# A change to a kernel

A Trainium2 kernel in raw Bass. Each change is traced through the code before it is run; then its result is given, and at the end why.

## The inputs

From the reference program:

~~~python
D_MODEL = 1024
BATCH = 1
SEQ = 256
DEPTH = 2
N_HEADS = 16
HEAD_DIM = D_MODEL // N_HEADS
ROPE_THETA = 10000.0
N_MIXERS = 2
DN_ALPHA = (2 * DEPTH) ** 0.25
DN_BETA = (8 * DEPTH) ** -0.25
LN_EPS = 1e-5
NEG = -1e30
FORCE = 1e9
NSA_KV_GROUPS = 4
NSA_HPG = N_HEADS // NSA_KV_GROUPS
NSA_KV_DIM = NSA_KV_GROUPS * HEAD_DIM
NSA_CMP_LEN = 32
NSA_CMP_STRIDE = 16
NSA_CMP_HIDDEN = 256
NSA_SEL_BLOCK = 64
NSA_SEL_TOPN = 16
NSA_WINDOW = 512
NSA_QB = 64
NSA_IN_DIM = D_MODEL + 6 * NSA_KV_DIM + 3 * N_HEADS
MOBA_BLOCK = 256
MOBA_TOPK = 3
MOBA_QB = 16
MOBA_IN_DIM = 3 * D_MODEL
N_EXPERTS = 16
N_GROUPS = 4
EXPERTS_PER_GROUP = N_EXPERTS // N_GROUPS
TOP_K = 2
D_EXPERT = 512
N_NSA_LAYERS = (DEPTH + 1) // 2
N_MOBA_LAYERS = DEPTH // 2
kernel_name = 'nsa_moba_interleaved_grouped_moe_deepnorm'
~~~

The reference program's inputs, by name, type and shape:

~~~text
x: float32 [1, 256, 1024]
nsa_w_in: float32 [1, 1024, 2608]
nsa_w_out: float32 [1, 1024, 1024]
nsa_cmp_k_w1: float32 [1, 2048, 256]
nsa_cmp_k_w2: float32 [1, 256, 64]
nsa_cmp_v_w1: float32 [1, 2048, 256]
nsa_cmp_v_w2: float32 [1, 256, 64]
nsa_cmp_k_pos: float32 [1, 32, 64]
nsa_cmp_v_pos: float32 [1, 32, 64]
moba_w_in: float32 [1, 1024, 3072]
moba_w_out: float32 [1, 1024, 1024]
router_w: float32 [1024, 16]
router_bias: float32 [16]
moe_w_gate: float32 [2, 16, 1024, 512]
moe_w_up: float32 [2, 16, 1024, 512]
moe_w_down: float32 [2, 16, 512, 1024]
ln_g: float32 [2, 2, 1024]
ln_b: float32 [2, 2, 1024]
~~~

## The kernel

This version passes the check below. Parts that the changes do not touch are left out, as marked.

~~~python
from collections import namedtuple
from contextlib import ExitStack
import numpy as np
import concourse.bass as bass
from concourse import mybir
F32 = mybir.dt.float32
F32R = mybir.dt.float32r
BF16 = mybir.dt.bfloat16
I32 = mybir.dt.int32
ALU = mybir.AluOpType
ACT = mybir.ActivationFunctionType
AX = mybir.AxisListType
P = 128
D, S = 1024, 256
T = S // P
KJ = D // P
H, DH = 16, 64
G, HPG = 4, 4
UNIT = 512
# ... lines 20 to 22 left out
CL, CS = 32, 16
NC = (S - CL) // CS + 1
CH = 256
E, EG = 16, 4
# ... lines 27 to 34 left out
CONST = {}
# ... lines 36 to 42 left out
def constants():
    c = np.zeros((P, NCONST), np.float32)
    def put(name, a):
        at, n = CONST[name]
# ... lines 47 to 60 left out
    tiles = lambda a: a.reshape(T, P, -1).transpose(1, 0, 2)
# ... lines 62 to 77 left out
def build(nc, x, consts, w_in0, w_out0, cmp_kw1, cmp_kw2, cmp_vw1, cmp_vw2, cmp_kpos, cmp_vpos,
          w_in1, w_out1, router_w, router_b, w_gate, w_up, w_down, ln_g, ln_b, ln_cols, out):
    ctx = ExitStack()
    with ctx:
        def sb(name, shape, dt=F32):
            return ctx.enter_context(nc.sbuf_tensor(name, shape, dt))
# ... lines 84 to 90 left out
        for n in range(SLOT):
            with ExitStack() as room:
                if n:
                    room.enter_context(nc.sbuf_tensor(f"below_slot{n}", [P, n, KJ * UNIT], F32))
                slot_r.append(room.enter_context(nc.sbuf_tensor(f"slot{n}_r", [P, KJ * UNIT], F32R)))
        ring = sb("ring", [P, SLOT, KJ * UNIT])
        wh = sb("wh", [P, WBUF, UNIT], F32R)
        wl = sb("wl", [P, WBUF, UNIT], F32R)
        cst = sb("cst", [P, NCONST])
        X = sb("X", [P, T, D])
        xh = sb("xh", [P, KJ, S], F32R)
        xl = sb("xl", [P, KJ, S], F32R)
        R2, R2r = sb_twice("R2", [P, T * D])
        R3, R3r = sb_twice("R3", [P, T * D])
        R4, R4r = sb_twice("R4", [P, T * D])
# ... lines 106 to 112 stand in the diff
        cmaskb = sb("cmaskb", [P, T, CS], BF16)
        over = sb("over", [1, 2], I32)
        ps = ctx.enter_context(nc.psum_tensor("ps", [P, 8, 512], F32))
        def const(name):
            at, n = CONST[name]
            return cst[:, at:at + n]
        ident = const("ident")
# ... lines 120 to 137 stand in the diff
        FIRST_HI = [parts(R3r[:, :]) + parts(R4r[:, 0:D]) + parts(R56r[:, 5 * D:6 * D]),
                    parts(R2r[:, :]) + parts(R56r[:, 2 * D:3 * D]) + parts(R56r[:, 5 * D:6 * D])]
        Y = R4[:, :].rearrange("p (a c) -> p a c", a=T)
        yT = R3[:, :].rearrange("p (j t) -> p j t", j=KJ)
        Xp = [v[:, :, :].rearrange("p j t -> p (j t)").rearrange("p (a j c) -> p a j c", a=T, j=KJ) for v in (xh, xl)]
# ... lines 143 to 151 stand in the diff
        raw = R2[:, :].rearrange("p (a g u c) -> p a g u c", a=T, g=2 * G, u=2)
        hg = R4[:, D:D + CH]
        hgT = R4[:, D + 256:D + 384].rearrange("p (k c) -> p k c", k=2)
        w2 = R4[:, D + 512:D + 768].rearrange("p (w k c) -> p w k c", w=2, k=2)
        kcT = R4[:, D + 768:D + 832]
        Pc = R4[:, D:D + 512]
        vblk = R4[:, D + 512:D + 768].rearrange("p (u c) -> p u c", u=2)
        vcols = R3[:, D + 256:D + 768].rearrange("p (k u c) -> p k u c", k=2, u=2)
        PTc = R3[:, D + 256:D + 768].rearrange("p (u t) -> p u t", u=2)
        kca = R3[:, D:D + 64]
        kcb = R3[:, D + 64:D + 128]
        kcr = R3[:, D + 128:D + 256]
# ... lines 164 to 166 left out
        gate_w = wh[:, 0:WBUF:2].rearrange("p b (j k c) -> p b j k c", j=KJ // 2, k=2)
        gate_T = R3[:, D + 768:D + 1024]
        both = R4[:, D + 832:D + 896]
        Y_BANK, LOGITS = [4, 5, 6, 5], [4, 7]
        Pm = wh[:, 0].rearrange("p (a e c) -> p a e c", a=T, e=4)
        GP = R4[:, 3 * FE:4 * FE].rearrange("p (a e c) -> p a e c", a=T, e=4)
        PmT = wl[:, 2].rearrange("p (b a c) -> p b a c", b=2, a=T)
# ... lines 174 to 182 stand in the diff
        half = tiny(T)
        rstd = tiny(T)
        less = tiny(1)
        rb = tiny(E)
        sc = tiny(T * E).rearrange("p (a e) -> p a e", a=T)
        bs = tiny(T * E).rearrange("p (a e) -> p a e", a=T)
        cg = tiny(T * E * EG)
        ch = tiny(E)
        rank = tiny(T * E)
        sel2 = tiny(E)
        gs = tiny(EG)
# ... lines 194 to 210 left out
        cmpw_used = sem("cmpw_used")
        wo_hi, wo_lo = sem("wo_hi"), sem("wo_lo")
        bconst, blank = sem("bconst"), sem("blank")
        out_done = sem("out_done")
        round_over = sem("round_over")
        dve_step, pool_step = sem("dve_step"), sem("pool_step")
        LS = namedtuple("LS", "xt xh xt_sb proj rope_mul roped copied tr tr_copied s_done mx exp coef scaled "
# ... lines 218 to 225 stand in the diff
        c_scored, c_less, c_exp, c_scaled, c_t, c_t_sb = (sem(f"cmp_{n}") for n in "scored less exp scaled t t_sb".split())
        LN = namedtuple("LN", "stats rstd x_ready")
        N = LN(*(sem(f"ln_{n}") for n in LN._fields))
        def ready(k, t, w):
            return 2 * (k * T + t) + w + 1
        RT = namedtuple("RT", "scaled stats y_sb grw xt xt_sb logits fixed score sel pos hot table over xp xl ln_in")
        R = RT(*(sem(f"route_{n}") for n in RT._fields))
        rbase = [RT(*[0] * len(RT._fields)), RT(scaled=1, stats=4, y_sb=4, grw=1, xt=4, xt_sb=4, logits=T, fixed=T, score=T, sel=T, pos=T, hot=1, table=1, over=1,
                                               xp=2 * T, xl=2 * T, ln_in=32)]
# ... lines 235 to 272 left out
        def wait_consumed(eng, what):
# ... lines 274 to 279 left out
            elif n in OUT:
                l, w = divmod(OUT.index(n), 2)
                eng.wait_ge(L.mix, base[l].mix + T + w + 1)
            elif n in U0:
                l = U0.index(n)
                eng.wait_ge(L.proj, base[l].proj + T)
# ... lines 286 to 291 left out
        def wait_buffer(eng, c):
# ... lines 293 to 295 left out
            if c == GATES:
                eng.wait_ge(L.proj, 11)
                return
            l, v, j = (0, c // KJ, c % KJ) if c < GATES else (1, (c - GATES - 1) // KJ, (c - GATES - 1) % KJ)
            if j == KJ - 1:
                eng.wait_ge(L.proj, base[l].proj + 2 * (v + 2))
            else:
                eng.wait_ge(w_used, (4 * l + v) * (KJ - 1) + j + 1)
        def ropes(l, n):
# ... lines 305 to 319 stand in the diff
            n = sum(WO_AT[:m])
            return [(n, WO[n])] if l == 0 and WO_AT[m] else []
        block = ctx.enter_context(nc.Block())
        @block.sync
        def _(sp):
            def unit_src(u):
                if u < 5:
                    return w_in0[:, NSA_COLS[u]:NSA_COLS[u] + UNIT]
                if u < 7:
                    return w_out0[:, (u - 5) * UNIT:(u - 4) * UNIT]
# ... lines 330 to 332 left out
            def slot_free(what):
                if BEFORE[AT[what]]:
                    wait_consumed(sp, BEFORE[AT[what]])
                elif SLOT_OF[AT[what]] == SLOT:
                    l = what[1] // (6 * PAIRS)
                    sp.wait_ge(L.mix, base[l].mix + 2 * T)
# ... lines 339 to 376 left out
            def load_ln(k, signal):
                l, s = k // 2, k % 2
                sp.dma_start(lnw[:, 0], ln_g[l, s:s + 1].to_broadcast([P, D])).then_inc(signal, 16)
                sp.dma_start(lnw[:, 1], ln_b[l, s:s + 1].to_broadcast([P, D])).then_inc(signal, 16)
# ... lines 381 to 411 left out
            for l in range(2):
# ... lines 413 to 419 left out
                sp.wait_ge(L.pt, B.pt + ITEMS[l])
# ... lines 421 to 438 left out
            sp.dma_start(out[P:S, 0:UNIT], X[:, 1, 0:UNIT]).then_inc(out_done, 16)
            sp.wait_ge(L.scaled, base[1].scaled + ITEMS[1] + 1)
            sp.dma_start(out[P:S, UNIT:D], X[:, 1, UNIT:D]).then_inc(out_done, 16)
            sp.wait_ge(out_done, 48)
        def bc(ap, axis, n):
            ap = ap.unsqueeze(axis)
            shape = list(ap.shape)
            shape[axis] = n
            return ap.to_broadcast(shape)
        V = [R4[:, 0:D].rearrange("p (a c) -> p a c", a=T), R4[:, :].rearrange("p (a c) -> p a c", a=T)]
        kT = R3[:, :].rearrange("p (j t) -> p j t", t=S)
        @block.tensor
        def _(pe):
            mm, tp = nc.tensor.matmul, nc.tensor.transpose
            def transpose_tile(a, signal, bank, wait):
# ... lines 454 to 462 left out
            def project(l, i):
                B = base[l]
                n = 2 * i
                if n >= 4:
                    if ropes(l, n - 3):
                        pe.wait_ge(L.rope_mul, B.rope_mul + ropes(l, n - 3))
                    if copies(l, n - 3):
                        pe.wait_ge(L.copied, B.copied + copies(l, n - 3))
                for j in range(KJ):
                    c = chunk(U0[l] + i, j)
                    pe.wait_ge(w_lo, c + 1)
                    for a in range(T):
                        to, tok = ps[:, (n + a) % 4, :], slice(a * P, (a + 1) * P)
# ... lines 476 to 478 left out
                        if j == KJ - 1:
                            last.then_inc(L.proj, 1)
                    if j < KJ - 1:
                        last.then_inc(w_used, 1)
            def project_first(l):
                B = base[l]
                for a in range(T):
                    for j in range(KJ):
                        if j % 4 == 0:
                            pe.wait_ge(L.xt_sb, B.xt_sb + 2 * a + j // 4 + 1)
                        if a == 0:
                            pe.wait_ge(first_lo, KJ * l + j + 1)
                        to, tok = ps[:, a, :], slice(a * P, (a + 1) * P)
# ... lines 492 to 494 left out
                        if j == KJ - 1:
                            last.then_inc(L.proj, 1)
                        if a == 0 and j == (6, 4)[l]:
                            transpose_x(l, 1)
            def transpose_x(l, a):
                transpose_tile(a, L.xt, 2 * a, (lambda w: pe.wait_ge(x_in[a], 16)) if l == 0 else
                               (lambda w: pe.wait_ge(N.x_ready, ready(1, a, w))))
            def transpose_roped(l, r):
                B = base[l]
                pe.wait_ge(L.roped, B.roped + r + 1)
                if r >= 2:
                    pe.wait_ge(L.tr_copied, B.tr_copied + r - 1)
                elif l == 0:
                    pe.wait_ge(stat_done, 4)
                narrow = l == 0 and r < 4
                for b in range(2 if narrow else 4):
                    st = stage[r % 2]
                    last = tp(ps[:, 4 + r % 2, b * P:(b + 1) * P], st[:, b * P:(b + 1) * P], ident)
# ... lines 513 to 519 stand in the diff
                    pe.wait_ge(bconst, 3)
# ... lines 521 to 571 stand in the diff
                pe.wait_ge(v_blocks, 1)
                for a in range(2):
                    mm(ps[:, 6 + a, 0:T * P], identb[:, :], bc(cmaskb[:, :, :], 2, H // 2), start=True, stop=False,
                       skip_group_check=True)
                for t in range(T):
                    for jq in range(H // 2):
                        for a in range(2):
                            h, g = slice(64 * a, 64 * a + 64), 2 * (jq // 4) + a
                            at = t * P + jq * CS
                            last = mm(ps[:, 6 + a, at:at + CS], qT[h, jq, t * P:(t + 1) * P], kcT[h, g * CS:(g + 1) * CS],
                                      start=False, stop=True, skip_group_check=True)
                last.then_inc(c_scored, 1)
            def compressed_probs_transposed():
                pe.wait_ge(c_scaled, 1)
                for u in range(2):
                    for t in range(T):
                        at = (t * 2 + u) * P
                        last = tp(ps[:, 7, u * S + t * P:u * S + (t + 1) * P], Pc[:, at:at + P], ident)
                last.then_inc(c_t, 1)
            def attention(l):
                n = ITEMS[l]
                for m in range(n + 3):
                    if m < n:
                        scores(l, m)
                    elif m < n + T:
                        pe.wait_ge(L.exp, base[l].exp + m - 1)
# ... lines 598 to 609 left out
            def mix_out(l, a, w, js):
# ... lines 611 to 614 left out
                for j in js:
                    if a == 0 and w == 0:
                        pe.wait_ge(L.ot_sb, B.ot_sb + j + 1)
                    if a == 0 and j >= pieces and (j == pieces or j % 4 == 0):
                        pe.wait_ge(*landing(("unit", u), j // 4))
                    to, tok = ps[:, 2 * a + w, :], slice(a * P, (a + 1) * P)
# ... lines 621 to 627 left out
                if j == KJ - 1:
                    last.then_inc(L.mix, 1)
# ... lines 630 to 632 left out
            def transpose_y(l, a, w):
# ... lines 634 to 637 left out
                last.then_inc(R.xt, 1)
            def logits(l, a, w):
                pe.wait_ge(R.xt_sb, rbase[l].xt_sb + (2 if a == 0 else 3 + w))
# ... lines 641 to 649 left out
            def count_before(a):
                before, ones = const("before"), const("ones")
                to = ps[:, LOGITS[a], 3 * E:4 * E]
# ... lines 653 to 657 left out
                for b in range(T):
                    last = mm(ps[0:1, 7, 4 * E:5 * E], ones[:, 0:1], sel[:, b], start=False, stop=(b == T - 1),
                              skip_group_check=True)
# ... lines 661 to 668 left out
            def gather_rows(bank, js, n):
                rows = X[:, 1].rearrange("p (c j) -> p j c", j=KJ)
# ... lines 671 to 704 left out
            def from_hidden(rd, slots, order, second=None):
                for n, (k, w) in enumerate(order):
                    if second and n == 4:
                        for to in second:
                            pe.wait_ge(*landing(to, 1))
                    for e in range(2):
                        at = (2 * k + w) * UNIT
# ... lines 712 to 723 left out
            def experts(l):
# ... lines 725 to 727 left out
                for bank in range(4):
                    gather_rows(bank, (2 * bank, 2 * bank + 1), 4 * SLOTS).then_inc(rd.gathered, 1)
# ... lines 730 to 798 left out
            for l in range(2):
# ... lines 800 to 807 left out
                if l == 0:
                    pe.wait_ge(L.copied, B.copied + 2)
# ... lines 810 to 838 left out
                    pe.wait_ge(L.rope_mul, B.rope_mul + ropes(0, 6))
# ... lines 840 to 860 left out
                    last.then_inc(L.proj, 1)
# ... lines 862 to 864 left out
                    tp(ps[:, 7, 256:320], kcr[0:64, :], ident[0:64, 0:64]).then_inc(kct, 1)
# ... lines 866 to 894 left out
                pe.wait_ge(R.scaled, C.scaled + 1)
# ... lines 896 to 908 left out
        def _(act):
            copy = nc.scalar.copy
            def split_hi(u, j):
# ... lines 912 to 915 left out
                copy(wh[:, c % WBUF], in_slot(("unit", u))[:, j * UNIT:(j + 1) * UNIT]).then_inc(w_hi, 1)
            def tr_copy(l, r):
                B = base[l]
                act.wait_ge(L.tr, B.tr + r + 1)
# ... lines 920 to 927 left out
                copy(dst, ps[:, 4 + r % 2, 0:n * P].rearrange("p (b t) -> p b t", b=n)).then_inc(L.tr_copied, 1)
            def copy_rows(rd, xe, bank, js, n):
                copy(xe[:, js.start:js.stop, 0:n], ps[:, bank, :].rearrange("p (j c) -> p j c", c=n)).then_inc(rd.xa, 1)
# ... lines 931 to 968 left out
            for l in range(2):
                B, C = base[l], rbase[l]
                def x_hi(a, ws=range(2)):
                    for w in ws:
                        n = 2 * a + w
                        act.wait_ge(L.xt, B.xt + n + 1)
                        copy(xh[:, 4 * w:4 * w + 4, a * P:(a + 1) * P], ps[:, n, :].rearrange("p (j t) -> p j t", j=4)
                             ).then_inc(L.xh, 1)
                def first_unit_hi(js=range(KJ)):
                    for j in js:
# ... lines 979 to 984 left out
                        copy(FIRST_HI[l][j], in_slot(("unit", U0[l]))[:, j * UNIT:(j + 1) * UNIT]).then_inc(first_hi, 1)
# ... lines 986 to 994 left out
                if l == 0:
                    for i in range(1, 5):
                        for j in range(KJ):
                            split_hi(i, j)
                            if i == 1 and j in (1, 3):
                                n = j // 2
                                act.wait_ge(L.proj, B.proj + n + 1)
                                copy(raw[:, n], bc(ps[:, n, :].rearrange("p (g c) -> p g c", g=2 * G), 2, 2)).then_inc(L.copied, 1)
# ... lines 1003 to 1005 left out
                            if i in (2, 3) and j in (4, 7):
                                n = 2 * (i - 1) + j // 7
                                act.wait_ge(L.proj, B.proj + n + 1)
                                act.wait_ge(L.rope_mul, n - 1)
                                c = 256 * (n // 2 - 1)
                                copy(V[0][:, n % 2, c:c + 256], ps[:, n % 4, 256:512]).then_inc(L.copied, 1)
# ... lines 1012 to 1015 left out
                    copy(gate_w[:, :, :, 0, 0:3 * H], wgt.rearrange("p (b j) c -> p b j c", b=2)).then_inc(w_hi, 1)
# ... lines 1017 to 1019 left out
                    copy(hgT, ps[:, 7, 0:2 * P].rearrange("p (k c) -> p k c", k=2)[:, :, 0:64]).then_inc(hgt_sb, 1)
                    for k in range(2):
                        copy(vcols[:, k].rearrange("p u (i c) -> p u i c", i=4),
                             bc(ps[:, 7, k * P + 64:(k + 1) * P].rearrange("p (u c) -> p u c", u=2), 2, 4)).then_inc(hgt_sb, 1)
                    act.wait_ge(gates_t, 1)
                    copy(gate_T, ps[:, 2, 0:S]).then_inc(gates_t_sb, 1)
                    act.wait_ge(L.proj, B.proj + 11)
                    nc.scalar.activation(gates, ps[:, 2, S:S + 128].rearrange("p (a h) -> p a h", a=T)[:, :, 0:3 * H],
                                         ACT.Sigmoid).then_inc(L.copied, 1)
# ... lines 1029 to 1031 left out
                    copy(kcT, ps[:, 7, 256:320]).then_inc(kct_sb, 1)
                else:
                    def values(c):
                        act.wait_ge(L.proj, B.proj + 9 + c)
                        copy(V[1][:, c % 2, (c // 2) * UNIT:(c // 2 + 1) * UNIT], ps[:, c % 4, :]).then_inc(L.copied, 1)
                    for i in range(1, 6):
                        for j in range(KJ):
                            split_hi(7 + i, j)
                            if i >= 2 and j in (1, 2):
                                tr_copy(1, 2 * (i - 2) + j - 1)
                            if i == 5 and j in (4, 6):
                                values(j // 2 - 2)
                    values(2)
                    values(3)
# ... lines 1046 to 1061 stand in the diff
                        copy(WO_HI[w][j], in_slot(("unit", OUT[w]))[:, j * UNIT:(j + 1) * UNIT]).then_inc(wo_hi, 1)
                    if l == 0 and m == 1:
                        act.wait_ge(c_less, 1)
                        nc.scalar.activation(Pc, Pc, ACT.Exp).then_inc(c_exp, 1)
                def rows_copy(a, w):
                    if (a, w) == (1, 1):
                        act.wait_ge(L.mix, B.mix + 4)
                    else:
                        act.wait_ge(R.stats, C.stats + 2 * a + w + 1)
                    copy(Y[:, a, w * UNIT:(w + 1) * UNIT], ps[:, 2 * a + w, :]).then_inc(R.y_sb, 1)
                def rows_transposed(a, w):
                    n = 2 * a + w
                    act.wait_ge(R.xt, C.xt + n + 1)
                    copy(yT[:, 4 * w:4 * w + 4, a * P:(a + 1) * P], ps[:, Y_BANK[n], :].rearrange("p (j t) -> p j t", j=4)
                         ).then_inc(R.xt_sb, 1)
                def rows_hi(a, w):
                    c = slice(64 * w, 64 * w + 64)
                    act.wait_ge(N.x_ready, ready(2 * l, a, w))
                    if a == 0 and w == 0:
                        act.wait_ge(L.mix, B.mix + 3)
                    copy(Xp[0][:, a, :, c], X[:, a].rearrange("p (c j) -> p j c", j=KJ)[:, :, c]).then_inc(R.xp, 1)
# ... lines 1083 to 1106 left out
                if l == 1:
                    act.wait_ge(R.scaled, C.scaled + 2)
# ... lines 1109 to 1111 left out
        def _(pool):
            tt = nc.gpsimd.tensor_tensor
            steps = [0]
            def step(ins):
                steps[0] += 1
                ins.then_inc(pool_step, 1)
                pool.wait_ge(pool_step, steps[0])
            def rows_lo(l, t):
                for w in range(2):
                    c = slice(64 * w, 64 * w + 64)
                    pool.wait_ge(R.xp, rbase[l].xp + 2 * t + w + 1)
                    tt(Xp[1][:, t, :, c], X[:, t].rearrange("p (c j) -> p j c", j=KJ)[:, :, c],
                       Xp[0][:, t, :, c], ALU.subtract).then_inc(R.xl, 1)
            def weigh(rd, e0, n):
                return tt(GP[:, :, 0:n], Pm[:, :, 0:n], bc(gate[:, :, e0], 3, SLOTS), ALU.mult).then_inc(rd.gp, 1)
# ... lines 1127 to 1142 left out
            step(nc.gpsimd.memset(half, -0.5))
            for l in range(2):
                B, C = base[l], rbase[l]
                for r in range(8):
                    pool.wait_ge(L.rope_mul, B.rope_mul + r + 1)
                    n = 256 if l == 0 and r < 4 else UNIT
                    tt(stage[r % 2][:, 0:n], stage[r % 2][:, 0:n], rope_b[r % 2][:, 0:n], ALU.add).then_inc(L.roped, 1)
                    if l == 0 and r == 7:
                        pool.wait_ge(kc_rope, 1)
                        n = 64
                        tt(kcr[0:n, :].rearrange("p (u c) -> p u c", u=2), bc(kca[0:n, :], 1, 2), bc(kcb[0:n, :], 1, 2),
# ... lines 1154 to 1160 stand in the diff
                           ALU.subtract).then_inc(wo_lo, 1)
                def first_unit_lo(js):
                    for j in js:
                        pool.wait_ge(first_hi, KJ + j + 1)
                        to = in_slot(("unit", U0[1]))[:, j * UNIT:(j + 1) * UNIT]
                        tt(first_lo_at(1, j), to, FIRST_HI[1][j], ALU.subtract).then_inc(first_lo, 1)
                for k in (2 * l, 2 * l + 1):
                    for t in range(T):
# ... lines 1169 to 1172 left out
                        tt(rstd[:, t:t + 1], ve[:, t:t + 1], half[:, t:t + 1], ALU.pow).then_inc(N.rstd, 1)
# ... lines 1174 to 1188 left out
                else:
                    half_row = slice(UNIT, 2 * UNIT)
                    pool.wait_ge(R.ln_in, C.ln_in + 32)
                    pool.wait_ge(R.y_sb, C.y_sb + 5)
                    step(tt(X[:, 1, half_row], X[:, 1, half_row], lnw[:, 0, half_row], ALU.mult))
                    tt(X[:, 1, half_row], X[:, 1, half_row], lnw[:, 1, half_row], ALU.add).then_inc(L.scaled, 1)
        @block.vector
        def _(dve):
            tt, ts, copy = nc.vector.tensor_tensor, nc.vector.tensor_scalar, nc.vector.tensor_copy
            stt = nc.vector.scalar_tensor_tensor
            steps = [0]
            def step(ins):
                steps[0] += 1
                ins.then_inc(dve_step, 1)
                dve.wait_ge(dve_step, steps[0])
            def mask_copies():
                dve.wait_ge(c_in, 16)
                copy(identb[:, :], ident).then_inc(bconst, 1)
                copy(causalb[:, :], const("causal")).then_inc(bconst, 1)
                copy(cmaskb[:, :, :], const("cmask").rearrange("p (t k) -> p t k", t=T)).then_inc(bconst, 1)
            def split_x(l, a, ws=range(2)):
                for w in ws:
                    n = 2 * a + w
                    dve.wait_ge(L.xh, base[l].xh + n + 1)
                    j, t = slice(4 * w, 4 * w + 4), slice(a * P, (a + 1) * P)
                    tt(xl[:, j, t], ps[:, n, :].rearrange("p (j t) -> p j t", j=4), xh[:, j, t], ALU.subtract).then_inc(L.xt_sb, 1)
            def split_lo(u, j):
                c = chunk(u, j)
                dve.wait_ge(w_hi, c + 1)
                tt(wl[:, c % WBUF], in_slot(("unit", u))[:, j * UNIT:(j + 1) * UNIT], wh[:, c % WBUF], ALU.subtract).then_inc(w_lo, 1)
# ... lines 1219 to 1230 left out
            def rope(l, r):
                B = base[l]
                n = ROPE0[l] + r
                dve.wait_ge(L.proj, B.proj + n + 1)
                if r >= 2:
                    dve.wait_ge(L.tr, B.tr + r - 1)
# ... lines 1237 to 1241 left out
                src, to, to_b = ps[:, n % 4, 0:nh * DH], stage[r % 2][:, 0:nh * DH], rope_b[r % 2][:, 0:nh * DH]
                if l == 0 and nh == 8:
                    src = src.rearrange("p (a i c) -> p a i c", a=2, i=4)
                    to, to_b = (v.rearrange("p (i a c) -> p a i c", a=2, i=4) for v in (to, to_b))
                else:
                    src, to, to_b = (v.rearrange("p (h c) -> p h c", h=nh) for v in (src, to, to_b))
                rope_mul(src, to, to_b, cos, sin).then_inc(L.rope_mul, 1)
            def rope_mul(src, to, to_b, cos, sin):
                def like(v, m):
                    for n in src.shape[1:-1]:
                        v = v.unsqueeze(1)
                    return v.to_broadcast(list(src.shape[:-1]) + [m])
                tt(to, src, like(cos, DH), ALU.mult)
                tt(to_b[..., 0:32], src[..., 32:64], like(sin[:, 0:32], 32), ALU.mult)
                return tt(to_b[..., 32:64], src[..., 0:32], like(sin[:, 32:64], 32), ALU.mult)
# ... lines 1257 to 1264 stand in the diff
                scores_ = ps[:, 6:8, 0:T * P].rearrange("p a (k n) -> p a k n", n=CS)
                pairs = lambda v: v.rearrange("p (k a) -> p a k", a=2)
                step(nc.vector.tensor_reduce(pairs(cmax), scores_, AX.X, ALU.max, negate=True))
                tt(Pc.rearrange("p (k a n) -> p a k n", a=2, n=CS), scores_, bc(pairs(cmax), 3, CS), ALU.add
                   ).then_inc(c_less, 1)
            def compressed_scale():
                dve.wait_ge(c_exp, 1)
                p3 = Pc.rearrange("p (h n) -> p h n", n=CS)
                step(nc.vector.tensor_reduce(csum, p3, AX.X, ALU.add))
                step(nc.vector.reciprocal(csum, csum))
                for t in range(T):
                    c = csum[:, t * H:(t + 1) * H].rearrange("p (u i a) -> p u i a", u=2, a=2)
                    last = tt(c, c, gates[:, t, 0:H].rearrange("p (u a i) -> p u i a", u=2, a=2), ALU.mult)
                step(last)
                tt(p3, p3, bc(csum, 2, CS), ALU.mult).then_inc(c_scaled, 1)
            def compressed_copy():
                dve.wait_ge(c_t, 1)
                copy(PTc, ps[:, 7, :].rearrange("p (u t) -> p u t", u=2)).then_inc(c_t_sb, 1)
            def coefficients(l, m):
                B = base[l]
# ... lines 1285 to 1298 stand in the diff
            def ln_stats(k, t):
                step(nc.vector.bn_aggr(mv[:, t], bst[:, t].rearrange("p w s -> p (w s)")))
                ts(ve[:, t:t + 1], mv[:, t, 1:2], EPS, None, ALU.add).then_inc(N.stats, 1)
            def ln_scale(t, w, bank, to=None):
                c = slice(w * UNIT, (w + 1) * UNIT)
                return stt(X[:, t, c] if to is None else to, ps[:, bank + w, :], mv[:, t, 0:1], lnw[:, 0, c], ALU.subtract, ALU.mult)
            def ln_shift(t, w, source=None):
                c = slice(w * UNIT, (w + 1) * UNIT)
                return stt(X[:, t, c], X[:, t, c] if source is None else source, rstd[:, t:t + 1], lnw[:, 1, c], ALU.mult, ALU.add)
            def layer_norm(k, t, bank, ln_in, ln_n, between=None, copied=None):
# ... lines 1309 to 1311 left out
                dve.wait_ge(ln_in, ln_n)
                for w in range(2):
                    if copied is not None:
                        dve.wait_ge(R.y_sb, copied + w + 1)
                    steps[0] += 1
                    ln_scale(t, w, bank, ps[:, bank + w, :] if k % 2 else None).then_inc(dve_step, 1)
                first = steps[0] - 1
                dve.wait_ge(N.rstd, k * T + t + 1)
                for w in range(2):
                    dve.wait_ge(dve_step, first + w)
                    ln_shift(t, w, ps[:, bank + w, :] if k % 2 else None).then_inc(N.x_ready, 1)
            def last_norm(n, C):
# ... lines 1324 to 1330 left out
                stt(less, mv[:, 1, 0:1], -1.0, rstd[:, 1:2], ALU.mult, ALU.mult).then_inc(R.scaled, 1)
                dve.wait_ge(R.ln_in, C.ln_in + 32)
                first = steps[0]
# ... lines 1334 to 1337 left out
                for m, (t, w) in enumerate(((0, 0), (0, 1), (1, 0))):
                    dve.wait_ge(dve_step, first + m + 1)
# ... lines 1340 to 1346 left out
            def choose(C, a):
# ... lines 1348 to 1356 left out
                stt(groups(sel[:, a]), bc(gsel[:, 0:EG], 2, EG), 0.5, s3, ALU.is_lt, ALU.mult).then_inc(R.sel, 1)
# ... lines 1358 to 1371 left out
            def fix_logits(l, a):
# ... lines 1373 to 1378 left out
                stt(bs[:, a], bs[:, a], rstd[:, a:a + 1], folded[:, E:2 * E], ALU.mult, ALU.subtract).then_inc(R.fixed, 1)
# ... lines 1380 to 1387 left out
            def copy_rows(rd, xe, bank, js, n):
                copy(xe[:, js.start:js.stop, 0:n], ps[:, bank, :].rearrange("p (j c) -> p j c", c=n)).then_inc(rd.xe, 1)
            def hidden(rd):
                by_row = lambda v: v.rearrange("p (c k) -> p k c", k=FJ)
                tt(hid.rearrange("p (k c) -> p k c", k=FJ), by_row(sg), by_row(ps[:, 1, :]), ALU.mult).then_inc(rd.h, 1)
            def copy_hidden(rd):
                copy(hT, ps[:, 0, :].rearrange("p (k c) -> p k c", k=FJ)).then_inc(rd.ht_sb, 1)
# ... lines 1395 to 1398 left out
            def rest_y(rd, w):
                stt(Yp[1][w], ps[:, 2 + w, :], slot_gate, Yp[0][w], ALU.mult, ALU.subtract).then_inc(rd.y_lo, 1)
# ... lines 1401 to 1448 left out
            nc.vector.memset(identb[:, :], 0.0).then_inc(blank, 1)
            nc.vector.memset(causalb[:, :], 0.0).then_inc(blank, 1)
            for l in range(2):
                B, C = base[l], rbase[l]
                if l == 0:
                    split_x(0, 0, (0,))
                    for j in range(KJ):
                        dve.wait_ge(first_hi, j + 1)
                        to = in_slot(("unit", U0[0]))[:, j * UNIT:(j + 1) * UNIT]
                        tt(first_lo_at(0, j), to, FIRST_HI[0][j], ALU.subtract).then_inc(first_lo, 1)
# ... lines 1459 to 1474 left out
                    tt(gate_w[:, :, :, 1, 0:3 * H], wgt.rearrange("p (b j) c -> p b j c", b=2), gate_w[:, :, :, 0, 0:3 * H], ALU.subtract).then_inc(w_lo, 1)
# ... lines 1476 to 1485 left out
                    dve.wait_ge(L.copied, 7)
# ... lines 1487 to 1496 left out
                n = ITEMS[l]
                for m in range(n + 4):
                    if m < n:
                        attention_max(l, m)
                    if 1 <= m <= n:
                        coefficients(l, m - 1)
                    if l == 0 and m == 1:
# ... lines 1504 to 1524 stand in the diff
                layer_norm(2 * l, 0, 0, L.ln_in, B.ln_in + 32, copied=C.y_sb)
                half_stats(1, 0, 2, L.mix, B.mix + 3).then_inc(R.stats, 1)
                fix_logits(l, 0)
                choose(C, 0)
                places(C, 0)
                one_hot_tile(0).then_inc(R.hot, 1)
                step(gate_values(C, 0))
# ... lines 1532 to 1534 left out
                dve.wait_ge(L.ln_in, B.ln_in + 32)
                ln_scale(1, 0, 2)
                ln_scale(1, 1, 2).then_inc(R.scaled, 1)
                fix_logits(l, 1)
                choose(C, 1)
                dve.wait_ge(R.scaled, C.scaled + 1)
# ... lines 1541 to 1591 left out
~~~

## The check

Each version is built for the chip and then run in the instruction-level simulator with its race detector on. The run must end, and the outputs must be finite and agree with the reference within bounds. A version can fail by a data race, a semaphore race, a deadlock, NaN or inf, wrong values, a read of memory that it has not written, or a refusal by the build. The simulator fills memory that was never written with NaN and refuses most reads of bytes that still belong to an earlier tile.

## Change 1, to the kernel above

~~~diff
--- before.py
+++ after.py
@@ -106,7 +106,7 @@
         R56, R56r = sb_twice("R56", [P, 6 * D])
         R5, R6 = R56[:, 0:3 * D], R56[:, 3 * D:6 * D]
         extra = R56[:, 2 * D:6 * D]
-        small = sb("small", [P, 832])
+        small = sb("small", [P, 864])
         rw = sb("rw", [P, KJ, E])
         identb = sb("identb", [P, P], BF16)
         causalb = sb("causalb", [P, P], BF16)
@@ -120,18 +120,20 @@
         used = [0]
         def tiny(n):
             used[0] += n
-            assert used[0] <= 832
+            assert used[0] <= 864
             return small[:, used[0] - n:used[0]]
         qT = R2[:, :].rearrange("p (j t) -> p j t", j=KJ)
         OT = [R6[:, 1536 + j * S:1536 + (j + 1) * S] for j in range(6)] + [R5[:, 2560 + j * S:2560 + (j + 1) * S] for j in range(2)]
-        R5r, R6r = R56r[:, 0:3 * D], R56r[:, 3 * D:6 * D]
-        OT_HI = [R6r[:, 1536 + j * S:1536 + (j + 1) * S] for j in range(6)] + [R5r[:, 2560:2560 + S]]
-        OT_LO = [R2r[:, j * S:(j + 1) * S] for j in range(7)]
+        R6r = R56r[:, 3 * D:6 * D]
+        OT_HI = [R6r[:, 1536 + j * S:1536 + (j + 1) * S] for j in range(5)]
+        OT_LO = [R2r[:, j * S:(j + 1) * S] for j in range(5)]
+        OT2_HI = [R6r[:, 1536 + u * 512:2048 + u * 512] for u in range(2)]
+        OT2_LO = [R2r[:, u * 512:(u + 1) * 512] for u in range(2)]
         flat = [v[:, :, :].rearrange("p j t -> p (j t)").rearrange("p (n c) -> p n c", c=UNIT) for v in (xh, xl)]
         WO_HI = [[flat[0][:, 0], flat[0][:, 1], flat[1][:, 0], flat[1][:, 1], wh[:, 0], flat[0][:, 2], flat[0][:, 3]],
                  [flat[1][:, 2], flat[1][:, 3], wh[:, 1], wh[:, 2], wl[:, 0], wl[:, 1], wl[:, 2]]]
-        PIECED = 7
-        WO_AT = [0] * 2 + [1] * 14
+        PIECED = 5
+        WO_AT = [0] * 2 + [1] * 10
         WO = [(w, j) for w in range(2) for j in range(PIECED)]
         OT2 = [R6[:, 1536 + u * 512:2048 + u * 512] for u in range(3)] + [R5[:, 2560:3072]]
         parts = lambda v: [v[:, n * UNIT:(n + 1) * UNIT] for n in range(v.shape[1] // UNIT)]
@@ -143,9 +145,9 @@
         XeT = [v[:, :].rearrange("p (j c) -> p j c", j=KJ) for v in (R2, R3)]
         stage = [R6[:, n * UNIT:(n + 1) * UNIT] for n in range(2)]
         rope_b = [R6[:, (2 + n) * UNIT:(3 + n) * UNIT] for n in range(2)]
-        P0 = R5[:, 2048:2560]
-        P1 = [R5[:, n * 1024:(n + 1) * 1024] for n in range(2)]
-        PTb = [R6[:, 512 * t:512 + 1024 * t].rearrange("p (a b k c) -> p a b k c", a=2, b=2, k=t + 1) for t in range(T)]
+        PR = [R5[:, n * 1024:(n + 1) * 1024] for n in range(2)]
+        PT = [R6[:, 0:1024].rearrange("p (a x) -> p a x", a=2),
+              R56[:, 2 * D:6 * D].rearrange("p (a x) -> p a x", a=2)[:, :, 0:512]]
         wgt = R5[:, 2048:2432].rearrange("p (j c) -> p j c", j=KJ)
         lnw = R5[:, 0:2 * D].rearrange("p (w c) -> p w c", w=2)
         stat_kv = [R5[:, n * 1024:(n + 1) * 1024].rearrange("p (m g n) -> p m g n", m=CL // 2, g=G) for n in range(2)]
@@ -174,9 +176,9 @@
         Yp = [[wh[:, 1 + w] for w in range(2)], [wl[:, w] for w in range(2)]]
         gates = tiny(T * 3 * H).rearrange("p (a h) -> p a h", a=T)
         posT = tiny(2 * 16).rearrange("p (w m) -> p w m", w=2)
-        sums = tiny(12).rearrange("p (m a b) -> p m a b", m=3, a=2)
-        nmax = tiny(8).rearrange("p (m a b) -> p m a b", m=2, a=2)
-        coef = tiny(12).rearrange("p (m a b) -> p m a b", m=3, a=2)
+        sums = tiny(24).rearrange("p (m a s) -> p m a s", m=3, a=2)
+        nmax = tiny(16).rearrange("p (m a s) -> p m a s", m=2, a=2)
+        coef = tiny(24).rearrange("p (m a s) -> p m a s", m=3, a=2)
         bst = tiny(T * 12).rearrange("p (a h s) -> p a h s", a=T, h=2)
         mv = tiny(T * 2).rearrange("p (a s) -> p a s", a=T)
         ve = tiny(T)
@@ -218,8 +220,8 @@
                               "pt pt_sb pv ot_sb mix ln_in")
         L = LS(*(sem(n) for n in LS._fields))
         base = [LS(*[0] * len(LS._fields)),
-                LS(xt=4, xh=4, xt_sb=4, proj=11, rope_mul=8, roped=8, copied=7, tr=8, tr_copied=8, s_done=16, mx=16, exp=16,
-                   coef=16, scaled=16, pt=16, pt_sb=16, pv=16, ot_sb=8, mix=4, ln_in=32)]
+                LS(xt=4, xh=4, xt_sb=4, proj=11, rope_mul=8, roped=8, copied=7, tr=8, tr_copied=8, s_done=12, mx=12, exp=12,
+                   coef=12, scaled=12, pt=12, pt_sb=12, pv=12, ot_sb=8, mix=4, ln_in=32)]
         gates_t, gates_t_sb = sem("gates_t"), sem("gates_t_sb")
         kcvc_t, stat_done, gelu, hg_t, hgt_sb, w2_done, kc_rope, kc_add, kct, kct_sb, v_blocks = (
             sem(n) for n in "kcvc_t stat_done gelu hg_t hgt_sb w2_done kc_rope kc_add kct kct_sb v_blocks".split())
@@ -305,15 +307,17 @@
             return max(0, min(n + 1 - ROPE0[l], ROPED[l]))
         def copies(l, n):
             return min(n + 1, 6) + (n >= 10) if l == 0 else max(0, n + 1 - 8)
-        ITEMS = [H, H // 2]
+        ITEMS = [12, 6]
+        tile_of = lambda m: min(m % 3, 1)
+        keys = lambda m: (tile_of(m) + 1) * P
+        segs = lambda m: UNIT // keys(m)
         def probs(m):
-            t = m % T
-            return (P1[m // 2 % 2] if t else P0).rearrange("p (a b k) -> p a b k", a=2, b=2)
+            return PR[m % 2].rearrange("p (a s k) -> p a s k", a=2, s=segs(m))
         def heads_of(l, m):
-            u = m // T
-            return [u, u] if l == 0 else [2 * u, 2 * u + 1]
-        def out_of(l, u, b):
-            return ps[:, 6 + u % 2, 0:S] if l == 0 else ps[:, 6 + u % 2, b * S:(b + 1) * S]
+            g, r = divmod(m, 3)
+            many = 2 if l == 0 else 4
+            first, n = (many * g, many) if r == 0 else (many * g + many // 2 * (r - 1), many // 2)
+            return range(first, first + n)
         def wo_lo_at(w, j):
             return slot_r[SLOT_OF[AT[("unit", OUT[w])]]][:, j * UNIT:(j + 1) * UNIT]
         def wo_chunk(l, m):
@@ -513,7 +517,7 @@
                 last.then_inc(L.tr, 1)
             def scores(l, m):
                 B = base[l]
-                t, n = m % T, (m % T + 1) * P
+                t, n, many = tile_of(m), keys(m), segs(m)
                 if m == 0:
                     pe.wait_ge(L.tr_copied, B.tr_copied + 8)
                     pe.wait_ge(L.copied, B.copied + copies(l, LAST[l] - 1))
@@ -521,51 +525,64 @@
                 if m >= 2:
                     pe.wait_ge(L.exp, B.exp + m - 1)
                 half_ = [slice(64 * a, 64 * a + 64) for a in range(2)]
-                to = [ps[:, 2 * t + a, 0:2 * n].rearrange("p (b k) -> p b k", b=2) for a in range(2)]
+                to = [ps[:, 2 * (m % 2) + a, :].rearrange("p (s k) -> p s k", s=many) for a in range(2)]
                 for a in range(2):
-                    mm(to[a][:, :, t * P:n], identb[:, :], bc(causalb[:, :], 1, 2), start=True, stop=False, skip_group_check=True)
-                if l == 0:
-                    jq = m // T
+                    mm(to[a][:, :, t * P:n], identb[:, :], bc(causalb[:, :], 1, many), start=True, stop=False, skip_group_check=True)
+                for i, jq in enumerate(heads_of(l, m)):
                     for a in range(2):
-                        last = mm(to[a], qT[half_[a], jq, t * P:(t + 1) * P], kT[half_[a], jq // 4:jq // 4 + 3:2, 0:n],
-                                  start=False, stop=True, skip_group_check=True)
-                else:
-                    for b, jq in enumerate(heads_of(l, m)):
-                        for a in range(2):
-                            last = mm(to[a][:, b], qT[half_[a], jq, t * P:(t + 1) * P], kT[half_[a], jq, 0:n],
-                                      start=False, stop=True, skip_group_check=True)
+                        if l == 0:
+                            at, k = to[a][:, 2 * i:2 * i + 2], kT[half_[a], jq // 4:jq // 4 + 3:2, 0:n]
+                        else:
+                            at, k = to[a][:, i], kT[half_[a], jq, 0:n]
+                        last = mm(at, qT[half_[a], jq, t * P:(t + 1) * P], k, start=False, stop=True, skip_group_check=True)
                 last.then_inc(L.s_done, 1)
             def transpose_probs(l, m):
                 B = base[l]
                 pe.wait_ge(L.scaled, B.scaled + m + 1)
                 if m >= 1:
                     pe.wait_ge(L.pt_sb, B.pt_sb + m)
-                p = probs(m)
+                p = PR[m % 2].rearrange("p (a x) -> p a x", a=2)
                 for a in range(2):
-                    for b in range(2):
-                        for k in range(m % T + 1):
-                            at = (b * (m % T + 1) + k) * P
-                            last = tp(ps[:, 4 + a, at:at + P], p[:, a, b, k * P:(k + 1) * P], ident)
+                    for x in range(4):
+                        last = tp(ps[:, 4 + a, x * P:(x + 1) * P], p[:, a, x * P:(x + 1) * P], ident)
                 last.then_inc(L.pt, 1)
             def times_v(l, m):
                 B = base[l]
-                u, t = divmod(m, T)
+                g, r = divmod(m, 3)
                 pe.wait_ge(L.pt_sb, B.pt_sb + m + 1)
-                if t == 0 and u >= 2:
-                    pe.wait_ge(L.ot_sb, B.ot_sb + u - 1)
+                if r == 0 and g >= 2 - l:
+                    pe.wait_ge(L.ot_sb, B.ot_sb + (4 if l else 2 * (g - 1)))
                 if m == 0 and l == 0:
                     pe.wait_ge(c_less, 1)
-                for b, jq in enumerate(heads_of(l, m)):
-                    for k in range(t + 1):
-                        for a in range(2):
-                            c = (256 * b + 64 * (2 * (jq // 4) + a)) if l == 0 else 128 * jq + 64 * a
-                            last = mm(out_of(l, u, b)[64 * a:64 * a + 64, t * P:(t + 1) * P], V[l][:, k, c:c + DH],
-                                      PTb[t][:, a, b, k], start=(t == 0 and b == 0), stop=False, skip_group_check=True)
-                if l == 0 and t:
-                    pe.wait_ge(c_t_sb, 1)
-                    rows = slice(32 * (u % 4), 32 * (u % 4) + 32)
-                    last = mm(out_of(0, u, 0), vblk[rows, u // 4, :], PTc[rows, u // 4, :], start=False, stop=True,
-                              skip_group_check=True)
+                pt = PT[m % 2]
+                half_ = [slice(64 * a, 64 * a + 64) for a in range(2)]
+                if l == 0:
+                    jq = 2 * g + max(r - 1, 0)
+                    bank = ps[:, 6 + g % 2, :].rearrange("p (i t) -> p i t", i=2)
+                    value = lambda k, b, a: V[0][:, k, 256 * b + 64 * (2 * (jq // 4) + a):256 * b + 64 * (2 * (jq // 4) + a) + DH]
+                    for b in range(2):
+                        for k in range(min(r, 1) + 1):
+                            for a in range(2):
+                                if r == 0:
+                                    p, at = pt[:, a].rearrange("p (i b c) -> p i b c", i=2, b=2)[:, :, b], bank[half_[a], :, 0:P]
+                                else:
+                                    p, at = pt[:, a, (2 * b + k) * P:(2 * b + k + 1) * P], bank[half_[a], r - 1, P:S]
+                                last = mm(at, value(k, b, a), p, start=(r == 0 and b == 0), stop=False, skip_group_check=True)
+                    if r:
+                        pe.wait_ge(c_t_sb, 1)
+                        rows = slice(32 * (jq % 4), 32 * (jq % 4) + 32)
+                        last = mm(bank[:, r - 1, :], vblk[rows, jq // 4, :], PTc[rows, jq // 4, :], start=False, stop=True,
+                                  skip_group_check=True)
+                else:
+                    for i, jq in enumerate(heads_of(1, m)):
+                        for k in range(min(r, 1) + 1):
+                            for a in range(2):
+                                if r == 0:
+                                    p, at = pt[:, a, i * P:(i + 1) * P], ps[half_[a], 6 + i // 2, i % 2 * S:i % 2 * S + P]
+                                else:
+                                    p, at = pt[:, a, (2 * i + k) * P:(2 * i + k + 1) * P], ps[half_[a], 5 + r, i * S + P:(i + 1) * S]
+                                last = mm(at, V[1][:, k, 128 * jq + 64 * a:128 * jq + 64 * a + DH], p,
+                                          start=(r == 0 and i % 2 == 0), stop=False, skip_group_check=True)
                 last.then_inc(L.pv, 1)
             def compressed_scores():
                 pe.wait_ge(kct_sb, 1)
@@ -1046,16 +1063,14 @@
                 n = ITEMS[l]
                 for m in range(n):
                     act.wait_ge(L.mx, B.mx + m + 1)
-                    if m >= 2 and m % T == 0:
+                    if m >= 2:
                         act.wait_ge(L.pt, B.pt + m - 1)
-                    if m >= 4 and m % T:
-                        act.wait_ge(L.pt, B.pt + m - 3)
-                    k = (m % T + 1) * P
+                    k = keys(m)
                     for a in range(2):
-                        for b in range(2):
-                            last = nc.scalar.activation(probs(m)[:, a, b], ps[:, 2 * (m % T) + a, b * k:(b + 1) * k], ACT.Exp,
-                                                        bias=nmax[:, m % 2, a, b:b + 1],
-                                                        accum_out=sums[:, m % 3, a, b:b + 1])
+                        for x in range(segs(m)):
+                            last = nc.scalar.activation(probs(m)[:, a, x], ps[:, 2 * (m % 2) + a, x * k:(x + 1) * k], ACT.Exp,
+                                                        bias=nmax[:, m % 2, a, x:x + 1],
+                                                        accum_out=sums[:, m % 3, a, x:x + 1])
                     last.then_inc(L.exp, 1)
                     for _, (w, j) in wo_chunk(l, m):
                         act.wait_ge(*landing(("unit", OUT[w]), j // 4))
@@ -1154,7 +1169,7 @@
                            ALU.add).then_inc(kc_add, 1)
                 for m in range(ITEMS[l]):
                     pool.wait_ge(L.coef, B.coef + m + 1)
-                    tt(probs(m), probs(m), bc(coef[:, m % 3], 3, (m % T + 1) * P), ALU.mult).then_inc(L.scaled, 1)
+                    tt(probs(m), probs(m), bc(coef[:, m % 3, :, 0:segs(m)], 3, keys(m)), ALU.mult).then_inc(L.scaled, 1)
                     for n, (w, j) in wo_chunk(l, m):
                         pool.wait_ge(wo_hi, n + 1)
                         tt(wo_lo_at(w, j), in_slot(("unit", OUT[w]))[:, j * UNIT:(j + 1) * UNIT], WO_HI[w][j],
@@ -1257,8 +1272,9 @@
             def attention_max(l, m):
                 B = base[l]
                 dve.wait_ge(L.s_done, B.s_done + m + 1)
-                k = (m % T + 1) * P
-                nc.vector.tensor_reduce(nmax[:, m % 2], ps[:, 2 * (m % T):2 * (m % T) + 2, 0:2 * k].rearrange("p a (b k) -> p a b k", b=2),
+                n = segs(m)
+                nc.vector.tensor_reduce(nmax[:, m % 2, :, 0:n],
+                                        ps[:, 2 * (m % 2):2 * (m % 2) + 2, :].rearrange("p a (s k) -> p a s k", s=n),
                                         AX.X, ALU.max, negate=True).then_inc(L.mx, 1)
             def compressed_less_max():
                 dve.wait_ge(c_scored, 1)
@@ -1285,14 +1301,31 @@
                 dve.wait_ge(L.exp, B.exp + m + 1)
                 if m >= 3:
                     dve.wait_ge(L.scaled, B.scaled + m - 2)
-                c = coef[:, m % 3]
-                last = nc.vector.reciprocal(c, sums[:, m % 3])
+                c = coef[:, m % 3, :, 0:segs(m)]
+                last = nc.vector.reciprocal(c, sums[:, m % 3, :, 0:segs(m)])
                 if l == 0:
                     step(last)
-                    jq, t = divmod(m, T)
-                    g = gates[:, t, H:3 * H].rearrange("p (b u a i) -> p u i a b", b=2, u=2, a=2)
-                    last = tt(c, c, g[:, jq // 4, jq % 4], ALU.mult)
+                    heads = heads_of(0, m)
+                    g = gates[:, tile_of(m), H:3 * H].rearrange("p (b u a i) -> p u a i b", b=2, u=2, a=2)
+                    c4 = c.rearrange("p a (i b) -> p a i b", b=2)
+                    last = tt(c4, c4, g[:, heads[0] // 4, :, heads[0] % 4:heads[0] % 4 + len(heads)], ALU.mult)
                 last.then_inc(L.coef, 1)
+            def collect(l, m):
+                B = base[l]
+                g, r = divmod(m, 3)
+                if r == 0 or (l == 0 and r == 1):
+                    return
+                u, bank = (g, 6 + g % 2) if l == 0 else (2 * g + r - 1, 5 + r)
+                dve.wait_ge(L.pv, B.pv + m + 1)
+                if l == 0 and u < 2:
+                    step(copy(OT2_HI[u], ps[:, bank, :]))
+                    tt(OT2_LO[u], ps[:, bank, :], OT2_HI[u], ALU.subtract).then_inc(L.ot_sb, 2)
+                elif l == 0 and u == 2:
+                    step(copy(OT_HI[4], ps[:, bank, 0:S]))
+                    tt(OT_LO[4], ps[:, bank, 0:S], OT_HI[4], ALU.subtract).then_inc(L.ot_sb, 1)
+                    copy(OT[5], ps[:, bank, S:2 * S]).then_inc(L.ot_sb, 1)
+                else:
+                    copy(OT2[u], ps[:, bank, :]).then_inc(L.ot_sb, 2)
             def half_stats(t, w, bank, signal, n):
                 dve.wait_ge(signal, n)
                 return nc.vector.bn_stats(bst[:, t, w, :], ps[:, bank + w, :])
@@ -1504,21 +1537,13 @@
                         compressed_less_max()
                     if 2 <= m < n + 2:
                         dve.wait_ge(L.pt, B.pt + m - 1)
-                        copy(PTb[m % T].rearrange("p a b k c -> p a (b k c)"), ps[:, 4:6, 0:2 * P * (m % T + 1)]).then_inc(L.pt_sb, 1)
+                        copy(PT[m % 2], ps[:, 4:6, :]).then_inc(L.pt_sb, 1)
                     if l == 0 and m == 2:
                         compressed_scale()
                     if l == 0 and m == 3:
                         compressed_copy()
-                    if m >= 4 and m % T:
-                        dve.wait_ge(L.pv, B.pv + m - 3)
-                        u = (m - 4) // T
-                        if l == 0 and u < 7:
-                            step(copy(OT_HI[u], ps[:, 6 + u % 2, 0:S]))
-                            tt(OT_LO[u], ps[:, 6 + u % 2, 0:S], OT_HI[u], ALU.subtract).then_inc(L.ot_sb, 1)
-                        elif l == 0:
-                            copy(OT[u], ps[:, 6 + u % 2, 0:S]).then_inc(L.ot_sb, 1)
-                        else:
-                            copy(OT2[u], ps[:, 6 + u % 2, :]).then_inc(L.ot_sb, 2)
+                    if m >= 4:
+                        collect(l, m - 4)
                 half_stats(0, 0, 0, L.mix, B.mix + 1).then_inc(R.stats, 1)
                 half_stats(0, 1, 0, L.mix, B.mix + 2).then_inc(R.stats, 1)
                 dve.wait_ge(R.stats, C.stats + 2)
~~~

### Trace

1. The hunks in order:
- `small` grows from 832 to 864 columns, and so does the assert.
- `OT_HI`/`OT_LO` shrink to five entries, `OT2_HI`/`OT2_LO` appear, `PIECED` becomes 5 and `WO_AT` has 2 zeros and 10 ones.
- `P0/P1/PTb` become `PR` (R5) and `PT` (R6, R5).
- `sums`, `nmax` and `coef` get four segments per half.
- `base[1]` attention counts go from 16 to 12.
- `ITEMS` becomes [12, 6], with `tile_of`, `keys`, `segs`, `heads_of`.
- PE: `scores` in banks 0-3, `transpose_probs` in 4-5, `times_v` in 6-7.
- ACT: exp loop and its waits. Pool: scaling shape. DVE: max, coefficients, `PT` copy, `collect`.

2. Space. The tiny growth is 12+8+12 = 32 columns, exactly 864-832, so the assert holds if it held before. SBUF grows by 128 bytes per partition. The total cannot be formed, since `SLOT`, `WBUF` and `NCONST` are left out.

3. Items. Layer 0, m=0: g=0, r=0, tile 0, 128 keys, 4 segments, heads 0,1. m=1: tile 1, 256 keys, 2 segments, head 0. m=2: head 1. m=6: heads 4,5. m=11: head 7. Layer 1, m=0: heads 0-3; m=1: 0,1; m=2: 2,3; m=5: 6,7. Every head meets both tiles once. Each item fills 2 x 512 columns.

4. Scores. For m=0 the causal matmul covers `to[a][:, :, 0:128]`, 512 columns, with start=True. For m=1 it covers columns 128:256 of two segments; the rest of the bank has clear bits, so the q·k matmul overwrites there and adds on the masked part. In layer 0, `2*i:2*i+2` gives segment 2i+b. N is at most 512. Banks are 2(m%2)+a, and `wait_ge(L.exp, m-1)` covers item m-2, the last user. DVE's max of m-2 precedes that exp through `mx`.

5. Exp and scaling. Could ACT overwrite `PR[m%2]` while PE still transposes item m-2? `act.wait_ge(L.pt, m-1)` is met only once item m-2 is transposed. `sums` is written for 0:segs only, and the reciprocal reads 0:segs only, so no unwritten column is read. `coef` has three slots and waits for `scaled >= m-2`. Pool's operands are [P,2,s] broadcast to [P,2,s,keys], all in SBUF, legal for that engine.

6. Gates. `(b u a i) -> u a i b`, indexed at u, gives [P,a,i,b]. For m=3 the heads are 2,3: slice 2:4, against c4 [P,2,2,2]. For m=1: [P,2,1,2] on both sides. The old `u i a b` indexed at u,i picked the same elements. The reciprocal is stepped before the multiply.

7. `PT` placement. PT[0] is R6[0:1024]. PT[1] comes from R56 columns 2048:2560 and 4096:4608, that is R5[2048:2560] and R6[1024:1536]. Neither touches `PR` (R5[0:2048]), OT (R6 from 1536) or OT2[3] (R5[2560:3072]). `wgt` lies under PT[1]; DVE's subtract of `wgt` follows ACT's copy through `w_hi`, and the first PT[1] write is at DVE m=3. `stage` lies under PT[0]; scores(0) waits `tr_copied + 8`, and `pt` follows it on PE.

8. `PT` reuse. DVE at m overwrites item m-4's buffer after `L.pt >= m-1`. Is times_v(m-4) finished? If PE issues times_v(m-3) in trip m, as `range(n + 3)` suggests, it comes before transpose(m-2); the Trainium skill's TensorE page has matmuls complete in program order. The calls themselves are in left-out lines 598-609.

9. Layer 0 `times_v`. Item 0 moves pt (i b c) at b, [128,2,128], into `bank[half, :, 0:P]`. Start at b=0 clears the bank for quadrants 0-1 (a=0), then 2-3 (a=1), matching the zero region of the skill's PSUM page. Item 1 writes `bank[half, 0, 128:256]` without start: bits are clear, so the first write overwrites and the next three add. The compressed matmul then adds over 0:256, all written. Item 2 does the same at i=1. The layout x = 2b+k matches the transposes. The heads 2g and 2g+1 share jq//4, so one `value` serves both.

10. Layer 1. Item 0 starts at i=0 and i=2, banks 6 and 7; i=1 and 3 find clear bits. Item 1 finishes bank 6, item 2 bank 7. Columns `i*S + P:(i+1)*S` are right.

11. Bank reuse. Layer 0: g=2 waits for `ot_sb >= 2` (u=0, bank 6); g=3 waits for 4. Layer 1: item 3 waits B+4, both banks collected. Does that wait hang? DVE collects item 2 in its m=6, after `pt >= 5`, which needs transpose(4) of PE trip 6. If the transpose stands before `times_v` in the trip, it is issued and DVE proceeds; in the opposite order it would hang. The deciding order is left out.

12. Compressed branch. Bank 7 holds its transposes. Item 1 waits `c_t_sb`, and the first write of bank 7 is item 3, later on PE. Item 0 waits `c_less` before bank 6.

13. Collect. Layer 0 skips r=0,1 and takes items 2,5,8,11, giving 2+2+(1+1)+2 = 8. Layer 1 takes items 1,2,4,5, giving 8. `base[1].ot_sb=8` agrees. OT2_LO[0] overwrites qT heads 0,1, last read by scores(2), before pv 3. OT_LO[4] overwrites head 4, last read by item 7; collected after item 8. OT[5] and OT2[3] are plain fp32, as `PIECED = 5` wants. Each HI copy is stepped before its subtract.

14. Output weights. Chunks run at m=2..11, ten in all, equal to len(WO). (1,0) now falls at m=7; `landing` and `wo_hi` guard it.

15. Partial `mix_out` calls. It waits `ot_sb >= j+1` on PE. If left-out lines call it inside the attention tail, how much is ready? Layer 0 before: 6 at trip n, 7 by n+2. Now 6 after transpose(n-2), and still 6 at n+2. Layer 1 before: 4 at n, 6 after transpose(n-1). Now 2 before transpose(4), 4 after it, 6 only at n+2. A call asking for j up to 5 at n+2 is met; an earlier or larger one would hang. Those lines are not printed.

16. Tail waits. `pe.wait_ge(L.exp, ... + m - 1)` at m=n frees banks 0,1 because n is still even. SP's `L.pt` wait uses `ITEMS`, so `lnw` lands over `PR` only after the last transpose.

17. Weighing. No printed line yields a race, a wrong count or a wrong layout. The riskiest new access is the single-bank accumulation of two heads across three items, closed by `start=(r == 0 and b == 0)` with the `ot_sb` wait. The rival outcome is a hang from `ot_sb` waits in the unseen tail. The forecast is a pass.

Verdict before the run: it passes the check (chance of passing: 70 in 100).

### Result

The version failed with a data race.

~~~text
PsumBankConflict: PSUM bank conflict (core 0): PE WRITE(ps) and the earlier PE WRITE(ps) both use PSUM bank 6, partitions 0-31, and nothing orders them: the earlier instruction is PE instruction #470 and engine PE is only synchronized with PE instructions through #461. PSUM collision: two Tensor Engine matmuls from different row tiles (stationary operands at SBUF partitions 0 and 32, tiling mode 32x128) write the same PSUM bank quadrant (partitions 0-127 and 0-127) without ordering. The PE array runs different row tiles of one tiling mode concurrently; on trn2 this is NRT error 1004 (PSUM_COLLISION) at 4 or more fp32 columns per matmul and silently wrong sums at 1-2 columns.
Prior Instruction I-1036 :  PE Matmult wait:S[cmp_t_sb]>=1 out=[dt.float32@ps_set+3072:[[4096, 128], [1, 256]]] in=[dt.float32@R3_set+1280:[[2048, 32], [1, 256]], dt.float32@R4_set+1536:[[2048, 32], [1, 128]]] start_tensor_calc=False stop_tensor_calc=True tile_size=(32, 128) tile_position=(0, 0)  update:S[pv]++1
Current Instruction I-1062 :  PE Matmult wait:S[cmp_t_sb]>=1 out=[dt.float32@ps_set+3328:[[4096, 128], [1, 256]]] in=[dt.float32@R3_set+66816:[[2048, 32], [1, 256]], dt.float32@R4_set+67072:[[2048, 32], [1, 128]]] start_tensor_calc=False stop_tensor_calc=True tile_size=(32, 128) tile_position=(32, 0)  update:S[pv]++1
~~~

## Trying a fix

The message names two PE matmuls in bank 6: I-1036, stationary rows 0-31, columns 0-255; and I-1062, stationary rows 32-63, columns 256-511. These are the compressed-branch matmuls of layer 0 items 1 and 2, heads 0 and 1. `rows = slice(32 * (jq % 4), ...)` gives each of the two heads its own row tile. The old `out_of` gave neighbouring heads different banks, and the `ot_sb` wait ordered reuse. The change's `bank = ps[:, 6 + g % 2, :]` puts both heads in one bank, where program order alone does not keep row tiles apart. Items 4/5, 7/8 and 10/11 repeat this. The repair can make each r=2 compressed matmul wait for its predecessor. Item m-1's compressed matmul raises `L.pv` to m, so waiting there keeps the shared-bank layout.

~~~diff
--- before.py
+++ after.py
@@ -571,4 +571,6 @@
                     if r:
                         pe.wait_ge(c_t_sb, 1)
+                        if r == 2:
+                            pe.wait_ge(L.pv, B.pv + m)
                         rows = slice(32 * (jq % 4), 32 * (jq % 4) + 32)
                         last = mm(bank[:, r - 1, :], vblk[rows, jq // 4, :], PTc[rows, jq // 4, :], start=False, stop=True,
~~~

Items 2, 5, 8 and 11 now wait for 2, 5, 8 and 11 completions on `pv`, each supplied by matmuls already issued, so the new wait cannot deadlock or miscount. Reuse of a bank by a later pair is ordered by `ot_sb`. No space or total changes. The remaining risk is a hidden hang: layer 1 item 3 needs `ot_sb` before DVE can pass transpose(4), and the `mix_out` calls are unseen. A pass is likelier than not. Chance of passing: 80 in 100.

The patched version passed the check.

The pass confirms that the unordered compressed pair was the only fault that the check met; the patched version was not run on a chip. The patch cures it with a completion wait and keeps the shared bank. The forecast has layer 1 reversed: PE item 3 needs `ot_sb`, which DVE raises only after transpose(4). No other printed place needs mending.

## Why change 1 failed

Rule, from the Trainium skill's PSUM page: matmuls from different row tiles of one tiling mode must not write one bank quadrant at the same time, and software has to order them. Disjoint columns do not help. Before the change, `6 + u % 2` put successive heads in alternate banks, and a bank's next head waited on `ot_sb`, which DVE raised only after it had waited on `pv`.

Chip harm is unclear: eight 128-row value matmuls of item 2 stand between the pair, and their effect there was not run.

The trace in hindsight. Step 9 went wrong: "The compressed matmul then adds over 0:256, all written. Item 2 does the same at i=1." It checked has_written bits and columns but never evaluated `rows` for jq=0 and 1 beside the shared `bank`. Step 17 then took this accumulation as closed by `start=(r == 0 and b == 0)` and the `ot_sb` wait, which layer 0 takes only at r == 0 and which cannot order items 1 and 2. The second `c_t_sb` wait was already met by item 1 and orders nothing between them either. Step 17's "No printed line yields a race" is therefore false.

Step 8 is loosely worded. If its "it" means times_v(m-3), it places that before transpose(m-2), while step 11 needs transpose(4) before times_v(3) to avoid a hang; if it means times_v(m-4), the order is right. `PT` reuse needs times_v(m-4), one trip earlier under the same guess, so either order within a trip would serve it.

The `ot_sb` hang left open in steps 11, 15 and 17 is absent: the patched version has the same waits and ended. Step 15's "an earlier or larger one would hang" is too strong: by its own count layer 0 has six after transpose(n-2), so a call there with j up to 5 can be met before trip n+2.

To carry over. When a change packs outputs that used separate PSUM banks into one, list the stationary operand's start partition for each matmul with fewer than 128 contraction rows, and see that different row tiles of one tiling mode writing the same bank quadrant, even at disjoint columns, are ordered by a wait on completion, directly or through another engine, or by an explicit drain; otherwise add one or keep the outputs in separate banks.
